# A change to a kernel

A Trainium2 kernel in raw Bass. Each change is traced through the code before it is run; then its result is given, and at the end why.

## The inputs

From the reference program:

~~~python
D_MODEL = 2048
BATCH = 1
SEQ = 512
DEPTH = 1
DEC_BATCH = 8
DEC_SEQ = 4
PAST_LEN = 4096
PAGE_SIZE = 128
D_MIX = D_MODEL
D_POOL = D_MIX // 2
POOL_WINDOWS = (2, 4, 8, 16)
POOL_GROUP = D_POOL // len(POOL_WINDOWS)
MAX_WIN = max(POOL_WINDOWS)
POOL_STATE = MAX_WIN - 1
D_SGU = D_MIX - D_POOL
SGU_HEADS = 8
SGU_HEAD_DIM = D_SGU // SGU_HEADS
CHUNK = 128
D_IN = D_POOL + 2 * D_SGU
MEM_LEN = 256
MEM_HEADS = 4
MEM_HEAD_DIM = D_MODEL // MEM_HEADS
PEER_HEADS = 8
PEER_N_KEYS = 128
PEER_N_EXPERTS = PEER_N_KEYS * PEER_N_KEYS
PEER_QUERY_DIM = 256
PEER_HALF = PEER_QUERY_DIM // 2
PEER_TOPK = 16
PEER_BLOCK = 128
ALPHA = (2.0 * DEPTH) ** 0.25
BETA = (8.0 * DEPTH) ** -0.25
LN_EPS = 1e-5
kernel_name = "hybrid_pool_sgu_peer_mem_decode_step"
_drawn_inputs = setup_inputs
def setup_inputs(seed: int = 0) -> dict:
    key = jax.random.key(seed)
    ks = jax.random.split(key, 32)
    def nrm(k, shape, scale=1.0):
        return jax.random.normal(k, shape, dtype=jnp.float32) * scale
    L, D = DEPTH, D_MODEL
    return {
        'x_prompt': nrm(ks[0], (BATCH, SEQ, D)),
        'x_sample': nrm(ks[1], (DEC_BATCH, DEC_SEQ, D)),
        'mem_prompt': nrm(ks[2], (BATCH, MEM_LEN, D)),
        'cache_pool': nrm(ks[3], (L, DEC_BATCH, POOL_STATE, D_POOL)),
        'cache_mem_k': nrm(ks[4], (L, DEC_BATCH, MEM_LEN, MEM_HEADS, MEM_HEAD_DIM)),
        'cache_mem_v': nrm(ks[5], (L, DEC_BATCH, MEM_LEN, MEM_HEADS, MEM_HEAD_DIM), BETA),
        'w_in': nrm(ks[6], (L, D, D_IN), D ** -0.5),
        'pool_w': nrm(ks[7], (L, len(POOL_WINDOWS), POOL_GROUP, POOL_GROUP), POOL_GROUP ** -0.5),
        'pool_scale': 1.0 + nrm(ks[8], (L, D_POOL), 0.02),
        'sgu_ln_g': 1.0 + nrm(ks[9], (L, D_SGU), 0.02),
        'sgu_ln_b': nrm(ks[10], (L, D_SGU), 0.02),
        'sgu_w': nrm(ks[11], (L, SGU_HEADS, CHUNK, CHUNK), CHUNK ** -0.5),
        'sgu_b': 1.0 + nrm(ks[12], (L, SGU_HEADS, CHUNK), 0.02),
        'w_out': nrm(ks[13], (L, D_MIX, D), BETA * D_MIX ** -0.5),
        'ln1_g': 1.0 + nrm(ks[14], (L, D), 0.02),
        'ln1_b': nrm(ks[15], (L, D), 0.02),
        'w_mq': nrm(ks[16], (L, D, D), D ** -0.5),
        'w_mk': nrm(ks[17], (L, D, D), D ** -0.5),
        'w_mv': nrm(ks[18], (L, D, D), BETA * D ** -0.5),
        'w_mo': nrm(ks[19], (L, D, D), BETA * D ** -0.5),
        'ln2_g': 1.0 + nrm(ks[20], (L, D), 0.02),
        'ln2_b': nrm(ks[21], (L, D), 0.02),
        'peer_wq': nrm(ks[22], (L, D, PEER_HEADS * PEER_QUERY_DIM), D ** -0.5),
        'peer_subkeys': nrm(ks[23], (L, 2, PEER_N_KEYS, PEER_HALF), PEER_HALF ** -0.5),
        'peer_u': nrm(ks[24], (L, PEER_N_EXPERTS, D), D ** -0.5),
        'peer_v': nrm(ks[25], (L, PEER_N_EXPERTS, D), BETA),
        'ln3_g': 1.0 + nrm(ks[26], (L, D), 0.02),
        'ln3_b': nrm(ks[27], (L, D), 0.02),
    }
def setup_inputs(seed=0):
    import zlib
    import numpy as np
    out = dict(_drawn_inputs(seed))
    spreads = {}
    factors = {'sgu_ln_g': 7.86,
     'sgu_ln_b': 8.426,
     'sgu_b': 2.792,
     'ln3_g': 24.166,
     'ln3_b': 23.602,
     'pool_scale': 3.002}
    for name, (base, spread) in spreads.items():
        noise = np.random.default_rng([zlib.crc32(name.encode()), seed]).standard_normal(out[name].shape)
        drawn = base * np.exp(spread * noise) if base else spread * noise
        out[name] = __import__('jax').numpy.asarray(drawn.astype(out[name].dtype))
    for name, factor in factors.items():
        out[name] = (out[name] * factor).astype(out[name].dtype)
    return out
~~~

## The kernel

This version passes the check below. Parts that the changes do not touch are left out, as marked.

~~~python
from contextlib import ExitStack
import concourse.bass as bass
from concourse import mybir
ALU = mybir.AluOpType
ACT = mybir.ActivationFunctionType
AX = mybir.AxisListType
F32 = mybir.dt.float32
FR = mybir.dt.float32r
U32 = mybir.dt.uint32
P = 128
D = 2048
KC = D // P
# ... lines 13 to 16 left out
T = SEQ + NS
HT = T // 2
# ... lines 19 to 27 left out
PH = 8
# ... lines 29 to 32 left out
EPS = 1e-5
ASCALE = float(D // AH) ** -0.5
NEG = -3.0e38
MK0, MV0, V0, U0, A0, WO0, MQ0, MO0, WQ0, NPANEL = 0, 16, 32, 40, 48, 56, 72, 88, 104, 120
BASE = 16512
XB = KC * T * 4
H_HI, H_LO, Y_HI, Y_LO = (BASE + n * XB for n in range(4))
RAW = BASE + 4 * XB
W_HI = RAW + 2 * D * 4
W_LO = W_HI + 2 * D * 4
CST = W_LO + 2 * D * 4
TMP = CST + 2368
TOP = 229344
def program(nc, a, o):
    ctx = ExitStack()
    with ctx:
# ... lines 49 to 54 left out
        def sem(name):
            return ctx.enter_context(nc.semaphore(name))
        h_hi = at("h_hi", H_HI, [P, KC, T], FR)
        h_lo = at("h_lo", H_LO, [P, KC, T], FR)
        r = at("r", H_HI, [P, KC, T])
        y_hi = at("y_hi", Y_HI, [P, KC, T], FR)
        y_lo = at("y_lo", Y_LO, [P, KC, T], FR)
        raw = at("raw", RAW, [P, 2, KC, P])
        w_hi = at("w_hi", W_HI, [P, 2, KC, P], FR)
        w_lo = at("w_lo", W_LO, [P, 2, KC, P], FR)
        ident = at("ident", CST, [P, P])
        mean16 = at("mean16", CST + 512, [P, P])
        mean8 = at("mean8", CST + 1024, [P, P])
        ln_g = at("ln_g", CST + 1536, [P, 3, KC])
        ln_b = at("ln_b", CST + 1728, [P, 3, KC])
# ... lines 70 to 74 left out
        mu = at("mu", TMP, [P, 2, HT])
        rs = at("rs", TMP + 2176, [P, 2, HT])
        sq = at("sq", TMP + 2 * 2176, [P, 2, 2, HT])
        yt = at("yt", TMP + 4 * 2176, [P, 2, T])
        ya = at("ya", TMP + 6 * 2176, [P, 2, T])
        pp = [ctx.enter_context(nc.psum_tensor(f"pp{i}", [P, 2, 512], F32)) for i in range(2)]
        pt = [ctx.enter_context(nc.psum_tensor(f"pt{i}", [P, 512], F32)) for i in range(2)]
        pl = ctx.enter_context(nc.psum_tensor("pl", [P, 2, 512], F32))
# ... lines 83 to 93 left out
        lo_ready = sem("lo_ready")
        panel_done = sem("panel_done")
        evacuated = sem("evacuated")
# ... lines 97 to 106 left out
        nsem = {"mu": sem("norm_mu"),
                "mu_out": sem("norm_mu_out"),
                "xc": sem("norm_xc"),
                "sq": sem("norm_sq"),
                "var": sem("norm_var"),
                "veps": sem("norm_veps"),
                "std": sem("norm_std"),
                "yt": sem("norm_yt"),
# ... lines 115 to 120 stand in the diff
            def wait(self, eng, name, count):
                before = self.k if name in ("mu", "mu_out", "veps", "std") else self.base
                if name == "hi":
                    before -= 8 if self.k else 0
                eng.wait_ge(nsem[name], before + count)
        sgu_norm, norm1, norm2, norm3 = Norm(0, 0, 8), Norm(1, 8, 16), Norm(2, 24, 16), Norm(3, 40, 16)
        block = ctx.enter_context(nc.Block())
        def pe_panel(pe, u, x_hi, x_lo, first=False, n=T):
            s = u[1]
            pe.wait_ge(lo_ready, u[0] + 1)
            if not first:
                pe.wait_ge(evacuated, u[0] - 1)
            parts = [(0, 0, HT), (1, HT, T)] if n == T else [(0, 0, n)]
            for k in range(KC):
                for w, x in ((w_hi, x_hi), (w_hi, x_lo), (w_lo, x_hi)):
                    for b, t0, t1 in parts:
                        last = nc.tensor.matmul(pp[s][:, b, 0:t1 - t0], w[:, s, k, :], x[:, k, t0:t1],
                                                start=(k == 0 and w is w_hi and x is x_hi),
                                                stop=(k == KC - 1 and w is w_lo))
            last.then_inc(panel_done, 1)
        def act_split(act, u, first=False):
            s = u[1]
            act.wait_ge(raw_in[s], u[2])
            if not first:
                act.wait_ge(panel_done, u[0] - 1)
            nc.scalar.activation(w_hi[:, s], raw[:, s], ACT.Copy).then_inc(hi_ready, 1)
        def dve_split(dve, u):
            s = u[1]
            dve.wait_ge(hi_ready, u[0] + 1)
            nc.vector.tensor_tensor(w_lo[:, s], raw[:, s], w_hi[:, s].bitcast(F32),
                                    ALU.subtract).then_inc(lo_ready, 1)
        def num(u):
            return (u, u % 2, 16 * (u // 2 + 1))
        def in_loop(u0, i, d):
            half = (u0 + d) // 2
            return (i * 2 + (u0 + d), d % 2, i * 16 + 16 * (half + 1))
        def pairs(eng, u0, n, body, skip_first=0, skip_last=0, issued=0):
            for c in range(issued, skip_first):
                body(num(u0 + c), c)
            if n - skip_first - skip_last >= 2:
                assert skip_first % 2 == 0
                with eng.Fori(skip_first // 2, (n - skip_last) // 2) as i:
                    for d in range(2):
                        body(in_loop(u0, i, d), i * 2 + d)
            for c in range(n - skip_last, n):
                body(num(u0 + c), c)
        def act_norm(act, nm, gain, bias, buf, hi_out=None, after=None):
            nm.wait(act, "mu", 1)
            nc.scalar.activation(mu[:, :, :], pl[:, :, 0:HT], ACT.Copy).then_inc(nsem["mu_out"], 1)
            for c in range(nm.n):
                nm.wait(act, "xc", c + 1)
                if c >= 2:
# ... lines 173 to 178 stand in the diff
                if c < nm.n:
                    nm.wait(act, "yt", c + 1)
                    if c >= 2:
                        nm.wait(act, "used", c - 1)
                    nc.scalar.activation(ya[:, c % 2, :], yt[:, c % 2, :], ACT.Identity,
                                         scale=gain[:, c:c + 1], bias=bias[:, c:c + 1]).then_inc(nsem["ya"], 1)
                if hi_out is not None and c >= 1:
                    nm.wait(act, "ya", c)
                    nc.scalar.activation(hi_out[:, c - 1, :], ya[:, (c - 1) % 2, :], ACT.Copy).then_inc(nsem["hi"], 1)
                if after is not None:
                    after(c)
        def flat(x):
            return x.rearrange("p b t -> p (b t)")
        def dve_norm(dve, nm, buf, lo_out=None, hi=None, after=None):
            nm.wait(dve, "mu_out", 1)
            for c in range(nm.n):
# ... lines 195 to 200 stand in the diff
            for c in range(nm.n + 2):
# ... lines 202 to 207 stand in the diff
                    nm.wait(dve, "hi", c)
                    nc.vector.tensor_tensor(lo_out[:, c - 1, :], ya[:, (c - 1) % 2, :],
# ... lines 210 to 215 stand in the diff
        row_tiles = [(a["mem_prompt"][0, t * P:(t + 1) * P, :], P, mem_hi, mem_lo, t * P) for t in range(MT)] + \
                    [(a["x_prompt"][0, t * P:(t + 1) * P, :], P, h_hi, h_lo, t * P) for t in range(NT)] + \
                    [(a["x_sample"].rearrange("b s d -> (b s) d"), NS, h_hi, h_lo, SEQ)]
        NG = KC // 4
        def row_views(m, part):
            _, rn, hi, lo, t0 = row_tiles[m // NG]
            g = m % NG
            ps = pt[m % 2][:, :].rearrange("p (q t) -> p q t", q=4)[:, :, 0:rn]
            return ps, (hi, lo)[part][:, 4 * g:4 * g + 4, t0:t0 + rn]
# ... lines 225 to 359 left out
        def _(sp):
# ... lines 361 to 418 left out
            def v_load(q, slot=0):
                for j in range(2):
                    sp.dma_start(vslot[slot][1][:, j, :], vv[q, j]).then_inc(v_in[j], 16)
# ... lines 422 to 427 left out
            sp.wait_ge(lo_ready, NPANEL)
# ... lines 429 to 482 left out
        def _(pe):
            mm, turn = nc.tensor.matmul, nc.tensor.transpose
# ... lines 485 to 500 left out
            def kv_turn(u, c, first=False):
                pe.wait_ge(evacuated, u[0] + 1)
# ... lines 503 to 507 left out
            pe_panel(pe, num(0), mem_hi, mem_lo, first=True, n=MEM)
            pe_panel(pe, num(1), mem_hi, mem_lo, first=True, n=MEM)
            kv_turn(num(0), 0, first=True)
            pe_panel(pe, num(2), mem_hi, mem_lo, n=MEM)
            kv_turn(num(1), 0, first=True)
            with pe.Fori(1, V0 // 2 - 1) as i:
                for d in range(2):
                    pe_panel(pe, in_loop(0, i, d + 1), mem_hi, mem_lo, n=MEM)
                    kv_turn(in_loop(0, i, d), 0)
# ... lines 517 to 528 stand in the diff
                sums_of(u0, 0, start=True)
                with pe.Fori(1, n // 2) as i:
                    for d in range(2):
                        pe_panel(pe, in_loop(u0, i, d), x_hi, x_lo)
                        sums_of(i * 2 + (u0 + d - 1), i * 2 + (d - 1))
                sums_of(u0 + n - 1, n - 1, stop=True).then_inc(nsem["mu"], 1)
            def variance(nm):
                nm.wait(pe, "mu_out", 1)
# ... lines 537 to 543 stand in the diff
            for h in range(SH):
                if h >= 2:
                    pe.wait_ge(ws_cp, h - 1)
                else:
                    pe.wait_ge(kvn_ready, V0)
                turn(pt[h % 2][:, 0:P], ws_n[:, h, :], ident[:, :]).then_inc(ws_tr, 1)
            summed(V0, 8, h_hi, h_lo, vt, sgu_norm)
            variance(sgu_norm)
            pe.wait_ge(ws_ready, 1)
            pe.wait_ge(ws_sin, 16 * DB)
            for h in range(SH + 1):
                if h < SH:
                    sgu_norm.wait(pe, "ya", h + 1)
# ... lines 557 to 560 left out
                    turn(pt[1][0:NS, 0:P], ya[:, h % 2, SEQ:T], ident[:, :]).then_inc(nsem["used"], 1)
                if h >= 1:
# ... lines 563 to 568 left out
                    mm(pp[k % 2][:, 1, 0:NS], vns[:, k, :], ws_s[:, k, :], start=True, stop=True).then_inc(s_done, 1)
# ... lines 570 to 572 left out
            for g in range(4):
                pe_panel(pe, num(A0 + 2 * g), h_hi, h_lo)
                pe_panel(pe, num(A0 + 2 * g + 1), h_hi, h_lo)
                pe.wait_ge(evacuated, A0 + 2 * g + 2)
# ... lines 577 to 586 left out
                for c in range(2):
                    for b in range(2):
                        out = pl[:, b, 0:HT] if c == 0 else pt[b][:, 0:HT]
                        for k in range(2):
                            last = mm(out, pw[:, k, c * P:(c + 1) * P], dp[:, k, b * HT:(b + 1) * HT],
                                      start=(k == 0), stop=(k == 1))
# ... lines 593 to 602 stand in the diff
                if n < DB * AH:
                    b, h = n // AH, n % AH
                    if h == 0:
                        pe.wait_ge(kv_in[b % 2], 16 * (b // 2 + 1))
                    if n >= 1:
                        pe.wait_ge(kr_a, n)
                        pe.wait_ge(kr_d, n)
                    for c in range(4):
                        for m in range(MT):
                            last = turn(pt[c // 2][:, (c % 2) * MEM + m * P:(c % 2) * MEM + (m + 1) * P],
# ... lines 613 to 638 left out
            for n in range(AH * NT + 2):
# ... lines 640 to 647 left out
                if n >= 2:
# ... lines 649 to 656 left out
                    if t == NT - 1:
                        pe.wait_ge(ps_pt, k + 1)
                        pe.wait_ge(vp_in, 16)
                        for c in range(4):
                            m0 = 4 * h + c
                            if m0 == 0:
                                pe.wait_ge(so_lo, 1)
                            if m0 >= 2:
                                pe.wait_ge(po_lo, m0 - 1)
                            for m in range(MT):
                                last = mm(pl[:, m0 % 2, :], vp[:, m, m0 * P:(m0 + 1) * P], ptt[:, h % 2, m, :],
# ... lines 668 to 680 stand in the diff
                if not first:
                    pe.wait_ge(sc_out, u - WQ0)
# ... lines 683 to 690 stand in the diff
                    pe_panel(pe, in_loop(WQ0, i, d), h_hi, h_lo)
                    select_scores(i * 2 + (WQ0 + d - 1), (d + 1) % 2)
            select_scores(NPANEL - 1, 1)
            def turn_rows(q, j, g, dst):
                if g == 0:
                    pe.wait_ge(u_in[j], q * 16 + 16)
                if not (isinstance(q, int) and q == 0 and j == 0 and g < 2):
# ... lines 698 to 729 left out
            pe.wait_ge(sc_out, 2 * PH)
            for g in range(4):
                turn_rows(0, 0, g, pl[:, g % 2, :])
            pe.wait_ge(evacuated, NPANEL)
# ... lines 734 to 739 left out
            for x in range(3):
# ... lines 741 to 745 left out
                turn(pt[1][:, 0:NS], src[0:NS, NT, :], ident[0:NS, 0:NS]).then_inc(ijt_done, 1)
# ... lines 747 to 794 left out
            last.then_inc(nsem["mu"], 1)
            norm3.wait(pe, "mu_out", 1)
            for c in range(KC):
                norm3.wait(pe, "sq", c + 1)
                for b in range(2):
                    last = mm(pl[:, b, 0:HT], mean16[:, :], sq[:, c % 2, b, :], start=(c == 0), stop=(c == KC - 1))
                last.then_inc(nsem["var"], 1)
            for c in range(KC):
                norm3.wait(pe, "ya", c + 1)
# ... lines 804 to 808 left out
                turn(pp[c % 2][0:NS, 1, 0:P], ya[:, c % 2, SEQ:T], ident[:, :]).then_inc(nsem["used"], 1)
        @block.scalar
        def _(act):
            f = nc.scalar.activation
            def next_split(u):
                if isinstance(u[0], int):
                    act_split(act, num(u[0] + 1), first=u[0] + 1 < 2)
                else:
                    v = u[0] + 1
                    act_split(act, (v, 1 - u[1], u[2] + 16 * u[1]))
            def panel(use, split=True):
                def body(u, c):
                    if split:
                        next_split(u)
                    act.wait_ge(panel_done, u[0] + 1)
                    use(u, c)
                return body
            for m in range(NG * len(row_tiles)):
                act.wait_ge(tr_done, m + 1)
                ps, hi = row_views(m, 0)
                f(hi, ps, ACT.Copy).then_inc(tr_hi, 1)
            act_split(act, num(0), first=True)
            for k in range(2):
                def kv_use(u, c, k=k):
# ... lines 833 to 836 left out
                    f(kvt[:, u[1], :], pp[u[1]][:, 0, 0:MEM], ACT.Copy).then_inc(evacuated, 1)
                pairs(act, k * 16, 16, panel(kv_use), skip_first=2)
            def vt_use(u, c):
                f(vt[:, c, :].rearrange("p (b t) -> p b t", b=2), pp[u[1]][:, :, 0:HT],
                  ACT.Gelu_apprx_tanh).then_inc(evacuated, 1)
            act.wait_ge(kvn_ready, V0)
            for h in range(SH):
                act.wait_ge(ws_tr, h + 1)
                f(ws_t[:, h, :], pt[h % 2][:, 0:P], ACT.Copy).then_inc(ws_cp, 1)
# ... lines 846 to 850 left out
            def u_use(u, c):
                if not isinstance(u[0], int) or c >= 2:
                    act.wait_ge(y_ready, c - 1)
                f(ug[:, u[1], :].rearrange("p (b t) -> p b t", b=2), pp[u[1]][:, :, 0:HT],
                  ACT.Gelu_apprx_tanh).then_inc(evacuated, 1)
                act.wait_ge(y_ready, c + 1)
                f(y_hi[:, c + SH, :], yf[:, u[1], :], ACT.Copy).then_inc(ysp_hi, 1)
            act.wait_ge(st_ready, SH)
            pairs(act, U0, 8, panel(u_use), skip_first=2)
            for g in range(4):
                for c in range(2):
                    def a_use(u, _, c=c):
# ... lines 863 to 866 left out
                        f(dp[:, c, :].rearrange("p (b t) -> p b t", b=2), pp[u[1]][:, :, 0:HT], ACT.Copy)\
                            .then_inc(evacuated, 1)
# ... lines 869 to 882 left out
                for c in range(2):
                    if c == 0:
                        f(yp[:, 0, :].rearrange("p (b t) -> p b t", b=2), pl[:, :, 0:HT], ACT.Copy,
                          scale=pscale[:, 2 * g:2 * g + 1]).then_inc(yp_ready, 1)
                    else:
                        for b in range(2):
                            last = f(yp[:, 1, b * HT:(b + 1) * HT], pt[b][:, 0:HT], ACT.Copy,
                                     scale=pscale[:, 2 * g + 1:2 * g + 2])
                        last.then_inc(yp_ready, 1)
# ... lines 892 to 902 stand in the diff
            for n in range(DB * AH):
                act.wait_ge(kr_tr, n + 1)
                if n >= 3:
                    act.wait_ge(ks_done, n - 2)
                f(kr[:, n % 3, 0:2, :], pt[0][:, :].rearrange("p (c m) -> p c m", c=2), ACT.Copy).then_inc(kr_a, 1)
            act.wait_ge(ss_max, 1)
            for h in range(AH):
                f(ssm[:, h, :], pp[h // 2][0:NS, h % 2, 0:MEM], ACT.Exp, bias=smx[:, 1, h:h + 1], scale=ASCALE,
                  accum_out=smx[:, 2, h:h + 1]).then_inc(ss_exp, 1)
            act.wait_ge(ss_tr, 1)
            f(pts[:, :, :], pt[0][:, 0:AH * MT * NS].rearrange("p (m t) -> p m t", t=NS), ACT.Copy).then_inc(ss_pt, 1)
            act.wait_ge(sv_done, DB)
            f(y_hi[:, :, SEQ:T], pl[:, 0, :].rearrange("p (c t) -> p c t", c=KC), ACT.Copy).then_inc(so_hi, 1)
            for n in range(AH * NT + 2):
# ... lines 917 to 922 left out
                if n >= 2:
# ... lines 924 to 928 left out
                    f(ptt[:, h % 2, :, t * P:(t + 1) * P], pt[k % 2][:, 0:MEM].rearrange("p (m t) -> p m t", m=MT),
                      ACT.Copy).then_inc(ps_pt, 1)
                    if t == NT - 1:
                        for c in range(4):
                            act.wait_ge(pv_done, 4 * h + c + 1)
# ... lines 934 to 941 stand in the diff
                act.wait_ge(sc_done, c + 1)
                f(sc[:, bass.ds(c, 1), 0:NT, :].rearrange("p x t k -> p (x t) k"),
                  pl[:, 0, :].rearrange("p (t k) -> p t k", t=NT), ACT.Copy)
                f(sc[0:NS, bass.ds(c, 1), NT, :].rearrange("p x k -> p (x k)"), pl[0:NS, 1, 0:P], ACT.Copy)\
                    .then_inc(sc_out, 1)
            def wq_use(u, c):
                if not isinstance(u[0], int) or c >= 2:
                    act.wait_ge(sc_done, c - 1)
                f(q2[:, u[1], :].rearrange("p (b t) -> p b t", b=2), pp[u[1]][:, :, 0:HT], ACT.Copy).then_inc(evacuated, 1)
# ... lines 951 to 957 stand in the diff
            def rows_hi(q, j, g, src, used):
                act.wait_ge(t_done, q * 8 + (4 * j + g + 1))
                if used is not None:
                    act.wait_ge(u_done, used)
                f(ut_hi[:, j, 4 * g:4 * g + 4, :], src.rearrange("p (c i) -> p c i", c=4), ACT.Copy).then_inc(t_hi, 1)
            def ahead_gelu(q, j):
                act.wait_ge(u_done, q * 2 + (j + 1))
                if not (isinstance(q, int) and q == 0):
                    act.wait_ge(ge_stored[j], q * 16)
                f(ge2[:, j, :].rearrange("p (b t) -> p b t", b=2), pp[j][:, :, 0:HT], ACT.Gelu_apprx_tanh)\
                    .then_inc(ge_done, 1)
            def ahead_column(q, j, tile=None):
                for g in range(4):
# ... lines 971 to 974 left out
                    if tile is not None:
                        for s in range(2):
                            n, t0 = group(tile, j, g, s)
                            act.wait_ge(g_done, n + 1)
                            f(gs[:, :, bass.ds(t0, 4)].rearrange("p j t -> p t j"),
                              pt[s][:, :].rearrange("p (t j) -> p t j", t=4), ACT.Copy).then_inc(g_out, 1)
                ahead_gelu(q, j)
            act.wait_ge(panel_done, NPANEL)
# ... lines 983 to 991 left out
            for x in range(3):
                act.wait_ge(ijt_done, x + 1)
                f(ijt[:, x, 0:SEQ], pt[0][:, :], ACT.Copy)
                f(ijt[:, x, SEQ:T], pt[1][:, 0:NS], ACT.Copy).then_inc(ijt_out, 1)
            gate_columns(act, ahead_column)
            def v_split_j(q, j, slot=0):
                act.wait_ge(v_in[j], q * 16 + 16)
                f(vslot[slot][0][:, j, :], vslot[slot][1][:, j, :], ACT.Copy).then_inc(vh_done, 1)
            def p_split_hi(q, par):
                for j in range(2):
                    act.wait_ge(gm_done, q * 2 + (j + 1))
                    f(p_hi[par][:, j, :], p_f[par][:, j, :], ACT.Copy).then_inc(ph_done, 1)
# ... lines 1004 to 1024 left out
            def act_pair(q, par, more=True):
                for j in range(2):
                    v_split_j(q - 1, j)
                for j in range(2):
# ... lines 1029 to 1033 left out
                    f(p_hi[par][:, j, :], p_f[par][:, j, :], ACT.Copy).then_inc(ph_done, 1)
# ... lines 1035 to 1043 left out
            def prompt_rows(c):
                if c >= 1:
                    k = c - 1
                    norm3.wait(act, "used", c)
                    if k >= 8 and k % 4 == 0:
                        act.wait_ge(o_out[k // 4 % 2], 32)
                    f(res[:, k // 4 % 2, :, k % 4, :], pp[k % 2][:, 0, :].rearrange("p (t n) -> p t n", t=NT),
                      ACT.Copy).then_inc(o_a, 1)
            act_norm(act, norm3, ln_g[:, 2, :], ln_b[:, 2, :], r, after=prompt_rows)
        @block.vector
        def _(dve):
            tt, ts, stt, copy = (nc.vector.tensor_tensor, nc.vector.tensor_scalar,
                                 nc.vector.scalar_tensor_tensor, nc.vector.tensor_copy)
            def split_next(u):
                dve_split(dve, (u[0] + 1, 1 - u[1], None))
# ... lines 1059 to 1061 left out
            dve.drain()
            nc.vector.reciprocal(inv_n[:, :, :], inv_n[:, :, :])
            for m in range(NG * len(row_tiles)):
                dve.wait_ge(tr_hi, m + 1)
                ps, hi = row_views(m, 0)
                _, lo = row_views(m, 1)
                tt(lo, ps, hi.bitcast(F32), ALU.subtract).then_inc(tr_free, 1)
            dve_split(dve, num(0))
            def kv_copy(u):
# ... lines 1071 to 1073 left out
                copy(kvn[:, u[1]], pt[u[1]][:, 0:MEM].rearrange("p (m n) -> p m n", m=MT)).then_inc(kvn_ready, 1)
# ... lines 1075 to 1081 left out
            def gate_of_head(c):
                if 1 <= c <= SH:
                    h = c - 1
                    sgu_norm.wait(dve, "used", c)
# ... lines 1086 to 1088 left out
                    copy(vns[:, h, :], pt[1][0:NS, 0:P]).then_inc(vn_ready, 1)
                if c >= 2:
# ... lines 1091 to 1094 left out
                    tt(st[:, h, SEQ:T].rearrange("p (b i) -> p b i", b=DB),
                       pp[h % 2][:, 1, 0:NS].rearrange("p (b i) -> p b i", b=DB),
                       sgu_bias[:, h:h + 1, 0:DS].to_broadcast([P, DB, DS]), ALU.add).then_inc(st_ready, 1)
            dve.wait_ge(bias_in, 16)
            dve_norm(dve, sgu_norm, vt, after=gate_of_head)
            def u_use(u, c):
                split_next(u)
                dve.wait_ge(evacuated, u[0] + 1)
                if not isinstance(u[0], int) or c >= 2:
                    dve.wait_ge(ysp_hi, c - 1)
                tt(yf[:, u[1], :], ug[:, u[1], :], st[:, c, :], ALU.mult).then_inc(y_ready, 1)
                dve.wait_ge(ysp_hi, c + 1)
                tt(y_lo[:, c + SH, :], yf[:, u[1], :], y_hi[:, c + SH, :].bitcast(F32), ALU.subtract).then_inc(ysp_lo, 1)
            dve.drain()
            pairs(dve, U0, 8, u_use, skip_first=2)
            for g, w in enumerate(WINDOWS):
# ... lines 1111 to 1116 left out
                while step < w:
# ... lines 1118 to 1121 left out
                    dve.drain()
                    src, srcs, step, n = dst, dsts, 2 * step, n + 1
                for c in range(2):
                    stt(dp[:, c, SEQ:T].rearrange("p (b s) -> p b s", b=DB), srcs[:, c, :, 16:20], 1.0 / w,
                        es[:, c, :, 16:20], ALU.mult, ALU.subtract)
                stt(dp[:, :, 16:SEQ], src[:, :, 32:], 1.0 / w, ep[:, :, 32:], ALU.mult, ALU.subtract)
                tt(dp[:, :, 0:16], src[:, :, 16:32], inv_n[:, g:g + 1, :].to_broadcast([P, 2, 16]), ALU.mult)
                dve.drain()
                tt(dp[:, :, 0:16], dp[:, :, 0:16], ep[:, :, 16:32], ALU.subtract).then_inc(d_ready, 1)
                for c in range(2):
                    dve.wait_ge(pp_hi, 2 * g + c + 1)
                    if g == 3 and c == 1:
# ... lines 1134 to 1150 stand in the diff
            copy(qm[:, :, :].rearrange("p c (b x) -> p c b x", x=36)[:, :, :, 0:DS],
                 qt[:, :, SEQ:T].rearrange("p c (b s) -> p c b s", b=DB)).then_inc(qm_ready, 1)
            for n in range(DB * AH):
                dve.wait_ge(kr_tr, n + 1)
                if n >= 3:
                    dve.wait_ge(ks_done, n - 2)
                copy(kr[:, n % 3, 2:4, :], pt[1][:, :].rearrange("p (c m) -> p c m", c=2)).then_inc(kr_d, 1)
# ... lines 1158 to 1160 left out
            dve.drain()
            ts(smx[:, 1, :], smx[:, 0, :], -ASCALE, None, ALU.mult).then_inc(ss_max, 1)
            dve.wait_ge(ss_exp, AH)
            nc.vector.reciprocal(smx[:, 3, :], smx[:, 2, :])
            dve.drain()
# ... lines 1166 to 1169 left out
            tt(y_lo[:, :, SEQ:T], pl[:, 0, :].rearrange("p (c t) -> p c t", c=KC), y_hi[:, :, SEQ:T].bitcast(F32),
               ALU.subtract).then_inc(so_lo, 1)
            for n in range(AH * NT + 2):
                if n < AH * NT:
# ... lines 1174 to 1177 left out
                    dve.drain()
                    ts(pst[:, n % 2, 1:2], pst[:, n % 2, 0:1], -ASCALE, None, ALU.mult).then_inc(ps_max, 1)
                    dve.wait_ge(ps_exp, n + 1)
                    nc.vector.reciprocal(pst[:, n % 2, 3:4], pst[:, n % 2, 2:3])
                    dve.drain()
                    ts(pr[:, n % 2, :], pr[:, n % 2, :], pst[:, n % 2, 3:4], None, ALU.mult).then_inc(ps_p, 1)
                if n >= 2 and (n - 2) % NT == NT - 1:
                    h = (n - 2) // NT
                    for c in range(4):
                        dve.wait_ge(po_hi, 4 * h + c + 1)
                        if h == 0 and c == 0:
                            dve.wait_ge(sv_done, DB)
# ... lines 1190 to 1197 stand in the diff
                for t in range(NT1):
                    mx(best[:, t, 0:8], vals[:, t, :])
                dve.drain()
                for t in range(NT1):
                    mi(where[:, t, 0:8], best[:, t, 0:8], vals[:, t, :])
# ... lines 1203 to 1205 left out
                dve.drain()
# ... lines 1207 to 1209 left out
                dve.drain()
# ... lines 1211 to 1214 left out
            def pick(h):
# ... lines 1216 to 1219 left out
                dve.drain()
                nc.vector.tensor_single_scalar(ab_u[:, 0], fi[:, :, :], 4, ALU.logical_shift_right)
                nc.vector.tensor_single_scalar(ab_u[:, 1], fi[:, :, :], 15, ALU.bitwise_and)
                dve.drain()
                copy(ab_f[:, :], ab_u[:, :]).then_inc(fin_ready, 1)
                next_rows()
                dve.drain()
# ... lines 1227 to 1232 left out
                   ALU.is_equal).then_inc(eq_ready, 1)
            def half_list(c):
                dve.wait_ge(sc_out, c + 1)
                h, p = c // 2, c % 2
                top16(sc[:, c], sc2, sv[:, h, p], si[:, h, p])
# ... lines 1238 to 1244 stand in the diff
            def rows_lo(q, j, g, src):
                dve.wait_ge(t_hi, q * 8 + (4 * j + g + 1))
                tt(ut_lo[:, j, 4 * g:4 * g + 4, :], src.rearrange("p (c i) -> p c i", c=4),
                   ut_hi[:, j, 4 * g:4 * g + 4, :].bitcast(F32), ALU.subtract).then_inc(t_lo, 1)
            turned = [0]
            def next_rows():
                n = turned[0]
                if n < 4 * (PICK_COLS + 1):
                    rows_lo(n // 8, n // 4 % 2, n % 4, pl[:, n % 2, :])
# ... lines 1254 to 1262 left out
            dve.drain()
            gw4 = gw[:, :, :].rearrange("p t (h k) -> p (t h) k", k=TOPK)
            copy(sums[:, 0, :], gw4[:, :, 0:1].rearrange("p n k -> p (n k)"))
            dve.drain()
# ... lines 1267 to 1270 left out
            dve.drain()
            nc.vector.reciprocal(sums[:, 1, :], sums[:, 0, :])
            dve.drain()
            tt(gw4, gw4, sums[:, 1, :].rearrange("p (n k) -> p n k", k=1).to_broadcast([P, 40, TOPK]), ALU.mult)
            dve.wait_ge(pool_step, PICK_STEPS * PH)
            dve.drain()
# ... lines 1277 to 1294 left out
            def gated(q, par, j):
                if j == 0:
                    dve.wait_ge(g_in, q * 16 + 16)
                tt(p_f[par][:, j, :], p_f[par][:, j, :], g2[:, j, :], ALU.mult).then_inc(gm_done, 1)
            def p_split_lo(q, par, j):
                dve.wait_ge(ph_done, q * 2 + (j + 1))
                tt(p_lo[par][:, j, :], p_f[par][:, j, :], p_hi[par][:, j, :].bitcast(F32), ALU.subtract).then_inc(pl_done, 1)
# ... lines 1302 to 1312 left out
            def add_out(q, c):
                dve.wait_ge(vd_done, q * KC + (c + 1))
                a3 = acc[:, c, :].rearrange("p (b t) -> p b t", b=2)
                tt(a3, a3, pp[c % 2][:, :, 0:HT], ALU.add).then_inc(acc_done, 1)
# ... lines 1317 to 1365 left out
            for c in range(KC + 2):
                if c < KC:
                    tt(yt[:, c % 2, :], h_hi[:, c, :].bitcast(F32), h_lo[:, c, :].bitcast(F32), ALU.add)
                    dve.drain()
                    stt(r[:, c, :], yt[:, c % 2, :], ALPHA, acc[:, c, :], ALU.mult, ALU.add).then_inc(nsem["hi"], 1)
            def sample_rows(c):
                if 1 <= c <= KC:
                    k = c - 1
                    norm3.wait(dve, "used", c)
                    if k >= 8 and k % 4 == 0:
                        dve.wait_ge(o_out[k // 4 % 2], 32)
                    copy(ress[:, k // 4 % 2, k % 4, :], pp[k % 2][0:NS, 1, 0:P]).then_inc(o_d, 1)
            dve_norm(dve, norm3, r, after=sample_rows)
        @block.gpsimd
        def _(pool):
            g = nc.gpsimd
            g.memset(ident[:, :], 0.0).then_inc(ident_zero, 1)
            g.memset(mean16[:, :], 1.0 / D).then_inc(ident_ready, 1)
            g.memset(mean8[:, :], 1.0 / (D // 2)).then_inc(ident_ready, 1)
# ... lines 1385 to 1399 left out
            def kv_store(k):
                out = o["kv"[k]][0, 0].rearrange("(m p) h d -> p m (h d)", p=P).rearrange("p m (c n) -> p m c n", n=P)
                def body(u, c):
                    if k == 0:
                        pool.wait_ge(evacuated, u[0] + 1)
                        pool.dma_start(k_scr[c], kvt[:, u[1], :]).then_inc(kt_stored[u[1]], 16)
                    pool.wait_ge(kvn_ready, u[0] + 1)
                    pool.dma_start(out[:, :, c, :], kvn[:, u[1]]).then_inc(nat_stored[u[1]], 16)
# ... lines 1408 to 1430 left out
            for n in range(4):
# ... lines 1432 to 1434 left out
                pool.wait_ge(evacuated, A0 + 2 * n + 2)
# ... lines 1436 to 1441 left out
                cs = slice(2 * n * P, 2 * (n + 1) * P)
                pool.dma_start(o["pp"][0, 0, :, cs], an[0:STATE].rearrange("p c n -> p (c n)")).then_inc(an_out, 16)
                for b in range(DB):
                    pool.dma_start(o["ps"][0, b, STATE - DS:STATE, cs],
# ... lines 1446 to 1453 stand in the diff
            norm2.wait(pool, "used", KC)
            g.iota(iota_k[:, :], pattern=[[1, P]], base=0, channel_multiplier=0, allow_small_or_imprecise_dtypes=True)
            g.iota(iota16[:, :], pattern=[[1, TOPK]], base=0, channel_multiplier=0,
                   allow_small_or_imprecise_dtypes=True).then_inc(iota_ready, 1)
# ... lines 1458 to 1474 left out
            for h in range(PH):
# ... lines 1476 to 1479 left out
                g.tensor_tensor(cv, sv[:, h, 0].rearrange("p t (x y) -> p t x y", y=1).to_broadcast([P, NT1, TOPK, TOPK]),
                                sv[:, h, 1].rearrange("p t (x y) -> p t x y", x=1).to_broadcast([P, NT1, TOPK, TOPK]),
                                ALU.add).then_inc(cand_ready, 1)
# ... lines 1483 to 1528 left out
~~~

## The check

Each version is built for the chip and then run in the instruction-level simulator with its race detector on. The run must end, and the outputs must be finite and agree with the reference within bounds. A version can fail by a data race, a semaphore race, a deadlock, NaN or inf, wrong values, a read of memory that it has not written, or a refusal by the build. The simulator fills memory that was never written with NaN and refuses most reads of bytes that still belong to an earlier tile.

## Change 1, to the kernel above

~~~diff
--- before.py
+++ after.py
@@ -115,6 +115,8 @@
                 "ya": sem("norm_ya"),
                 "hi": sem("norm_hi"),
                 "used": sem("norm_used")}
+        shift_done, shift_out = sem("shift_done"), sem("shift_out")
+        less_mu = sem("less_mu")
         class Norm:
             def __init__(self, k, base, n):
                 self.k, self.base, self.n = k, base, n
@@ -173,6 +175,8 @@
                     nm.wait(act, "var", c - 1)
                 nc.scalar.activation(sq[:, c % 2], buf[:, c, :].rearrange("p (b t) -> p b t", b=2),
                                      ACT.Square).then_inc(nsem["sq"], 1)
+            act_apply(act, nm, gain, bias, hi_out, after)
+        def act_apply(act, nm, gain, bias, hi_out=None, after=None):
             nm.wait(act, "veps", 1)
             nc.scalar.activation(rs[:, :, :], rs[:, :, :], ACT.Sqrt).then_inc(nsem["std"], 1)
             for c in range(nm.n + 1):
@@ -195,6 +199,8 @@
                 nc.vector.tensor_tensor(buf[:, c, :], buf[:, c, :], flat(mu[:, :, :]), ALU.subtract).then_inc(nsem["xc"], 1)
             nm.wait(dve, "var", nm.n)
             nc.vector.tensor_scalar(rs[:, :, :], pl[:, :, 0:HT], EPS, None, ALU.add).then_inc(nsem["veps"], 1)
+            dve_apply(dve, nm, buf, lo_out, hi, after)
+        def dve_apply(dve, nm, buf, lo_out=None, hi=None, after=None, less=None):
             nm.wait(dve, "std", 1)
             nc.vector.reciprocal(rs[:, :, :], rs[:, :, :])
             dve.drain()
@@ -202,6 +208,8 @@
                 if c < nm.n:
                     if c >= 2:
                         nm.wait(dve, "ya", c - 1)
+                    if less is not None:
+                        dve.wait_ge(less_mu, less + c + 1)
                     nc.vector.tensor_tensor(yt[:, c % 2, :], buf[:, c, :], flat(rs[:, :, :]), ALU.mult)\
                         .then_inc(nsem["yt"], 1)
                 if lo_out is not None and 1 <= c <= nm.n:
@@ -210,6 +218,44 @@
                                             hi[:, c - 1, :].bitcast(F32), ALU.subtract).then_inc(nsem["used"], 1)
                 if after is not None:
                     after(c)
+        def act_shift(act, k):
+            act.wait_ge(shift_done, k)
+            nc.scalar.activation(mu[:, :, :], pl[:, :, 0:HT], ACT.Copy, scale=float(KC)).then_inc(shift_out, 1)
+        def act_square(act, nm, c, slot):
+            nm.wait(act, "xc", c + 1)
+            if not isinstance(c, int) or c >= 2:
+                nm.wait(act, "var", c - 1)
+            nc.scalar.activation(sq[:, slot], r[:, bass.ds(c, 1), :].rearrange("p x (b t) -> p (x b) t", b=2),
+                                 ACT.Square).then_inc(nsem["sq"], 1)
+        def act_summed(act, u0, nm, split):
+            def body(u, c):
+                split(u)
+                if isinstance(u[0], int) and c == 1:
+                    act_shift(act, nm.k)
+                elif isinstance(u[0], int) and c == 2:
+                    act_square(act, nm, 0, 0)
+                    act_square(act, nm, 1, 1)
+                elif not isinstance(u[0], int) or c >= 3:
+                    act_square(act, nm, c - 1, 1 - u[1])
+            pairs(act, u0, KC, body, skip_first=4)
+            act_square(act, nm, KC - 1, 1)
+            act_split(act, num(u0 + KC + 1))
+            nm.wait(act, "mu", 1)
+            nc.scalar.activation(mu[:, :, :], pl[:, :, 0:HT], ACT.Copy).then_inc(nsem["mu_out"], 1)
+        def dve_less_shift(nm, c):
+            nc.vector.tensor_tensor(r[:, c, :], r[:, c, :], flat(mu[:, :, :]), ALU.subtract).then_inc(nsem["xc"], 1)
+        def dve_variance(dve, nm):
+            nm.wait(dve, "mu_out", 1)
+            nm.wait(dve, "var", KC)
+            nc.vector.tensor_tensor(rs[:, :, :], mu[:, :, :], mu[:, :, :], ALU.mult)
+            dve.drain()
+            for b in range(2):
+                last = nc.vector.scalar_tensor_tensor(rs[:, b, :], pt[b][:, 0:HT], EPS, rs[:, b, :], ALU.add, ALU.subtract)
+            last.then_inc(nsem["veps"], 1)
+        def pool_less_mean(pool, nm):
+            nm.wait(pool, "mu_out", 1)
+            for c in range(KC):
+                nc.gpsimd.tensor_tensor(r[:, c, :], r[:, c, :], flat(mu[:, :, :]), ALU.subtract).then_inc(less_mu, 1)
         mem_hi = at("mem_hi", Y_HI, [P, KC, MEM], FR)
         mem_lo = at("mem_lo", Y_HI + KC * MEM * 4, [P, KC, MEM], FR)
         rows = at("rows", Y_LO, [P, 3, D])
@@ -517,12 +563,50 @@
             pe_panel(pe, num(V0 - 1), mem_hi, mem_lo, n=MEM)
             kv_turn(num(V0 - 2), 0)
             kv_turn(num(V0 - 1), 0)
+            def squared(u0, nm):
+                def stats(c, slot, start=False, stop=False):
+                    nm.wait(pe, "sq", c + 1)
+                    for b in range(2):
+                        mm(pl[:, b, 0:HT], mean16[:, :], r[:, c, b * HT:(b + 1) * HT], start=start, stop=stop)
+                    for b in range(2):
+                        last = mm(pt[b][:, 0:HT], mean16[:, :], sq[:, slot, b, :], start=start, stop=stop)
+                        if stop and b == 0:
+                            last.then_inc(nsem["mu"], 1)
+                    last.then_inc(nsem["var"], 1)
+                for c in range(2):
+                    pe_panel(pe, num(u0 + c), y_hi, y_lo)
+                pe.wait_ge(evacuated, u0 + 1)
+                for b in range(2):
+                    last = mm(pl[:, b, 0:HT], mean16[:, :], r[:, 0, b * HT:(b + 1) * HT], start=True, stop=True)
+                last.then_inc(shift_done, 1)
+                pe_panel(pe, num(u0 + 2), y_hi, y_lo)
+                stats(0, 0, start=True)
+                stats(1, 1)
+                pe_panel(pe, num(u0 + 3), y_hi, y_lo)
+                stats(2, 0)
+                with pe.Fori(2, KC // 2) as i:
+                    for d in range(2):
+                        pe_panel(pe, in_loop(u0, i, d), y_hi, y_lo)
+                        stats(i * 2 + (d - 1), 1 - d)
+                stats(KC - 1, 1, stop=True)
+            def first_two(u0, nm):
+                pe.wait_ge(lo_ready, u0 + 2)
+                pe.wait_ge(evacuated, u0)
+                for k in range(KC):
+                    nm.wait(pe, "used", k + 1)
+                    for s in range(2):
+                        for w, x in ((w_hi, h_hi), (w_hi, h_lo), (w_lo, h_hi)):
+                            for b in range(2):
+                                last = mm(pp[s][:, b, 0:HT], w[:, s, k, :], x[:, k, b * HT:(b + 1) * HT],
+                                          start=(k == 0 and w is w_hi and x is h_hi),
+                                          stop=(k == KC - 1 and w is w_lo))
+                        if k == KC - 1:
+                            last.then_inc(panel_done, 1)
             def summed(u0, n, x_hi, x_lo, buf, nm):
                 def sums_of(u, c, start=False, stop=False):
                     pe.wait_ge(evacuated, u + 1)
                     for b in range(2):
-                        last = mm(pl[:, b, 0:HT], (mean16 if n == 16 else mean8)[:, :],
-                                  buf[:, c, b * HT:(b + 1) * HT], start=start, stop=stop)
+                        last = mm(pl[:, b, 0:HT], mean8[:, :], buf[:, c, b * HT:(b + 1) * HT], start=start, stop=stop)
                     return last
                 pe_panel(pe, num(u0), x_hi, x_lo)
                 pe_panel(pe, num(u0 + 1), x_hi, x_lo)
@@ -537,7 +621,7 @@
                 for c in range(nm.n):
                     nm.wait(pe, "sq", c + 1)
                     for b in range(2):
-                        last = mm(pl[:, b, 0:HT], (mean16 if nm.n == 16 else mean8)[:, :], sq[:, c % 2, b, :],
+                        last = mm(pl[:, b, 0:HT], mean8[:, :], sq[:, c % 2, b, :],
                                   start=(c == 0), stop=(c == nm.n - 1))
                     last.then_inc(nsem["var"], 1)
             pe.wait_ge(ws_in, 16)
@@ -593,10 +677,9 @@
                 last.then_inc(pm_done, 1)
             pe.wait_ge(pp_lo, 8)
             pe.wait_ge(ysp_lo, 8)
-            summed(WO0, 16, y_hi, y_lo, r, norm1)
-            variance(norm1)
-            norm1.wait(pe, "used", KC)
-            pairs(pe, MQ0, 16, lambda u, c: pe_panel(pe, u, h_hi, h_lo))
+            squared(WO0, norm1)
+            first_two(MQ0, norm1)
+            pairs(pe, MQ0, 16, lambda u, c: pe_panel(pe, u, h_hi, h_lo), skip_first=2, issued=2)
             pe.wait_ge(qm_ready, 1)
             pe.wait_ge(evacuated, MO0)
             for n in range(DB * AH + 1):
@@ -668,13 +751,12 @@
                                           start=(m == 0), stop=(m == MT - 1))
                             last.then_inc(pv_done, 1)
             pe.wait_ge(po_lo, KC)
-            summed(MO0, 16, y_hi, y_lo, r, norm2)
-            variance(norm2)
+            squared(MO0, norm2)
+            first_two(WQ0, norm2)
             pe.wait_ge(sub_in, 16)
             for p in range(2):
                 last = turn(pt[0][:, p * P:(p + 1) * P], sub_n[:, p, :], ident[:, :])
             last.then_inc(sub_tr, 1)
-            norm2.wait(pe, "used", KC)
             pe.wait_ge(sub_cp, 1)
             def select_scores(u, s, first=False):
                 pe.wait_ge(evacuated, u + 1)
@@ -683,8 +765,6 @@
                 for t in range(NT):
                     mm(pl[:, 0, t * P:(t + 1) * P], q2[:, s, t * P:(t + 1) * P], sub_t[:, s, :], start=True, stop=True)
                 mm(pl[0:NS, 1, 0:P], q2[:, s, SEQ:T], sub_t[:, s, :], start=True, stop=True).then_inc(sc_done, 1)
-            pe_panel(pe, num(WQ0), h_hi, h_lo)
-            pe_panel(pe, num(WQ0 + 1), h_hi, h_lo)
             select_scores(WQ0, 0, first=True)
             with pe.Fori(1, 8) as i:
                 for d in range(2):
@@ -892,11 +972,12 @@
                 for c in range(2):
                     act.wait_ge(yp_ready, 2 * g + c + 1)
                     f(y_hi[:, 2 * g + c, :], yp[:, c, :], ACT.Copy).then_inc(pp_hi, 1)
-            pairs(act, WO0, 16, lambda u, c: next_split(u))
-            act_norm(act, norm1, ln_g[:, 0, :], ln_b[:, 0, :], r, h_hi)
+            act_summed(act, WO0, norm1, next_split)
+            act_apply(act, norm1, ln_g[:, 0, :], ln_b[:, 0, :], h_hi)
             def q_use(u, c):
                 f(qt[:, c, :].rearrange("p (b t) -> p b t", b=2), pp[u[1]][:, :, 0:HT], ACT.Copy).then_inc(evacuated, 1)
-            pairs(act, MQ0, 14, panel(q_use))
+            panel(q_use, split=False)(num(MQ0), 0)
+            pairs(act, MQ0, 14, panel(q_use), skip_first=2, issued=1)
             panel(q_use)(num(MQ0 + 14), 14)
             panel(q_use, split=False)(num(MQ0 + 15), 15)
             act.wait_ge(qm_ready, 1)
@@ -934,8 +1015,8 @@
                             f(y_hi[:, 4 * h + c, 0:SEQ], pl[:, c % 2, :], ACT.Copy).then_inc(po_hi, 1)
             act.wait_ge(pv_done, KC)
             act_split(act, num(MO0))
-            pairs(act, MO0, 16, lambda u, c: next_split(u))
-            act_norm(act, norm2, ln_g[:, 1, :], ln_b[:, 1, :], r, h_hi)
+            act_summed(act, MO0, norm2, next_split)
+            act_apply(act, norm2, ln_g[:, 1, :], ln_b[:, 1, :], h_hi)
             act.wait_ge(sub_tr, 1)
             f(sub_t[:, :, :], pt[0][:, 0:2 * P].rearrange("p (c n) -> p c n", c=2), ACT.Copy).then_inc(sub_cp, 1)
             def scores_out(c):
@@ -951,7 +1032,8 @@
                 if not isinstance(u[0], int) or c >= 1:
                     scores_out(c - 1)
             act.wait_ge(sc_zero, 1)
-            pairs(act, WQ0, 14, panel(wq_use), skip_first=2)
+            panel(wq_use, split=False)(num(WQ0), 0)
+            pairs(act, WQ0, 14, panel(wq_use), skip_first=2, issued=1)
             panel(wq_use)(num(NPANEL - 2), 14)
             panel(wq_use, split=False)(num(NPANEL - 1), 15)
             scores_out(15)
@@ -1134,17 +1216,27 @@
                         dve.wait_ge(pm_done, 4)
                     tt(y_lo[:, 2 * g + c, :], yp[:, c, :], y_hi[:, 2 * g + c, :].bitcast(F32), ALU.subtract)\
                         .then_inc(pp_lo, 1)
-            def residual(u, c, free=None):
+            def residual(nm, u, c):
                 split_next(u)
                 dve.wait_ge(panel_done, u[0] + 1)
                 tt(yt[:, u[1], :], h_hi[:, c, :].bitcast(F32), h_lo[:, c, :].bitcast(F32), ALU.add)
                 dve.drain()
                 stt(r[:, c, :].rearrange("p (b t) -> p b t", b=2), yt[:, u[1], :].rearrange("p (b t) -> p b t", b=2),
                     ALPHA, pp[u[1]][:, :, 0:HT], ALU.mult, ALU.add).then_inc(evacuated, 1)
+                dve.drain()
+                if isinstance(u[0], int) and c == 1:
+                    dve.wait_ge(shift_out, nm.k)
+                    dve_less_shift(nm, 0)
+                if not isinstance(u[0], int) or c >= 1:
+                    dve_less_shift(nm, c)
+            def residual_norm(u0, nm, less):
+                pairs(dve, u0, KC, lambda u, c: residual(nm, u, c), skip_first=2)
+                dve_split(dve, num(u0 + KC + 1))
+                dve_variance(dve, nm)
+                dve_apply(dve, nm, r, h_lo, h_hi, less=less)
             dve.drain()
-            pairs(dve, WO0, 16, residual)
-            dve_norm(dve, norm1, r, h_lo, h_hi)
-            pairs(dve, MQ0, 14, lambda u, c: split_next(u))
+            residual_norm(WO0, norm1, 0)
+            pairs(dve, MQ0, 14, lambda u, c: split_next(u), skip_first=2, issued=1)
             split_next(num(MQ0 + 14))
             dve.wait_ge(qm_zero, 1)
             dve.wait_ge(evacuated, MO0)
@@ -1190,8 +1282,7 @@
                         tt(y_lo[:, 4 * h + c, 0:SEQ], pl[:, c % 2, :], y_hi[:, 4 * h + c, 0:SEQ].bitcast(F32),
                            ALU.subtract).then_inc(po_lo, 1)
             dve_split(dve, num(MO0))
-            pairs(dve, MO0, 16, residual)
-            dve_norm(dve, norm2, r, h_lo, h_hi)
+            residual_norm(MO0, norm2, KC)
             mx, mi, mr = nc.vector.max, nc.vector.max_index, nc.vector.match_replace
             NT1 = NT + 1
             def top16(vals, spare, best, where, between=lambda: None):
@@ -1238,7 +1329,7 @@
                 dve.drain()
                 copy(sif[:, h, p], si[:, h, p]).then_inc(sif_ready, 1)
             for c in range(2 * PH):
-                if c < 2 * PH - 1:
+                if 1 <= c < 2 * PH - 1:
                     split_next(num(WQ0 + c))
                 if c >= 2:
                     half_list(c - 2)
@@ -1446,8 +1537,10 @@
                                    an[STATE + DS * b:STATE + DS * (b + 1)].rearrange("p c n -> p (c n)"))\
                         .then_inc(an_out, 16)
             pool.wait_ge(an_out, 16 * 4 * (DB + 1))
+            pool_less_mean(pool, norm1)
             pool.wait_ge(panel_done, MO0)
             g.memset(qm[:, :, :], 0.0).then_inc(qm_zero, 1)
+            pool_less_mean(pool, norm2)
             pool.wait_ge(panel_done, WQ0)
             pool.dma_start(sub_n[:, :, :], a["peer_subkeys"][0].rearrange("s k d -> k s d")).then_inc(sub_in, 16)
             g.memset(sc[:, :, NT, :], 0.0).then_inc(sc_zero, 1)
~~~

### Trace

1. Hunks in diff order.
- New semaphores `shift_done`, `shift_out`, `less_mu`.
- `act_norm` and `dve_norm` are cut in two; the tails become `act_apply` and `dve_apply`, the latter with an optional `less_mu` wait.
- New helpers: `act_shift`, `act_square`, `act_summed`, `dve_less_shift`, `dve_variance`, `pool_less_mean` (buffers `mu`, `sq`, `rs`, `r`; PSUM `pl`, `pt`).
- PE: new `squared` and `first_two`; `summed` and `variance` now use `mean8` only.
- PE call sites for norm1 and norm2; the first two MQ and WQ panels move into `first_two`.
- ACT and DVE call sites, with `skip_first=2, issued=1`; the WQ split loop starts at c = 1.
- `residual` shifts `r`; Pool gets two calls of `pool_less_mean`.

2. Algebra. `act_shift` stores KC times the `mean16` product of chunk 0. That is 16/2048 times a sum over 128 partitions, the mean of chunk 0. Every chunk then loses that shift. The stats give m = E[x'] in `pl` and E[x'²] in `pt`. `dve_variance` forms `(pt + EPS) - mu*mu`, which is var + EPS, and `act_apply` takes its square root. Pool subtracts m from x'. Mean and variance come out right, and the shift keeps cancellation small.

3. Start of `squared`, u0 = 56. PE runs panels 56 and 57, waits `evacuated` 57, and multiplies `r[:, 0]` into `pl`. Does anything it needs sit behind `shift_out`? DVE at c = 0 splits 57, waits `panel_done` 57 and increments `evacuated` to 57. At c = 1 it splits 58, writes r[1], and only then waits `shift_out` 1. ACT at c = 1 splits 58 after `panel_done` 57, then waits `shift_done` 1. PE reaches the shift matmul with no wait on those. No cycle.

4. Next trips. PE panel 58 needs `lo_ready` 59, given before DVE's shift wait, and `evacuated` 57. `stats(0)` and `stats(1)` need `sq` 1 and 2 above base; ACT does both at c = 2, after `act_split` 59 on `panel_done` 58. They need `xc` 1 and 2, both from DVE c = 1. Panel 59 needs `lo_ready` 60, from DVE c = 2. `stats(2)` needs ACT c = 3, whose split of 60 waits `panel_done` 59 before its square waits `var` 1, already given.
Middle trip i = 2, d = 0: panel 60, then `stats(3, 1)`. ACT c = 4 splits 61 after `panel_done` 60 (panel 59), then squares chunk 3 into slot 1-0 = 1 after `var` 2. Both were met. At d = 1 it is chunk 4 in slot 0. Slots agree.

5. End of the loop. ACT c = 15 splits 72 and squares 14; the tail squares 15 in slot 1 and splits 73 after `panel_done` 72. DVE c = 15 splits 72, shifts r[15], then `dve_split(num(73))` waits for that ACT split. ACT's square 15 needs only `xc` 16, already issued. PE's `stats(15)` follows. No cycle. The SP loads for raw panel 73 are left out, so their waits cannot be followed.

6. Can the shift matmul's `pl` be overwritten before ACT reads it? `stats(0)` starts a new group in `pl` only after `sq` 1, which follows `xc` 1, which follows `shift_out`. Closed. The accumulations live in pl's two banks, `pt[0]` and `pt[1]`, apart from `pp`; the Trainium skill's PSUM page says a start clears the bits of its own bank only, so interleaving the four with the panels is sound.

7. Earlier users of `pt` and `pl`. For norm1, the pool mixing outputs are read by ACT into `yp`, then `yp_ready`, `pp_hi`, `pp_lo` 8, which PE awaits. For norm2, PE awaits `ps_pt` and `po_lo` KC. Afterwards the `sub_n` turn writes `pt[0]`, which DVE read in `dve_variance`; `first_two` awaits `used` 16, later on DVE. Closed.

8. `mu` is incremented on the `pt[0]` matmul while the `pt[1]` one still runs. ACT then reads `pl`, other banks, and the TensorE page has matmuls complete in program order, so both `pl` results are in. DVE reads `pt` after `var` KC. Is ACT overwriting the shift in `mu` while DVE reads it? `sq` 16 came after `xc` 16, DVE's last shift. Closed.

9. `r` aliases `h_hi`. Pool writes r[c] after `mu_out`, which follows PE's last read of `r` and all squares. DVE multiplies r[c] after `less_mu`, 1..16 for norm1 and 17..32 for norm2. ACT writes `h_hi[c]` only after `ya`, itself after `yt`. `first_two` reads chunk k after `used` k+1, meaning both halves are stored. Pool's operands are all SBUF, which it may use.

10. Counts. Norm1 has k = 1, base 8; norm2 k = 2, base 24. Each pass gives one `mu`, `mu_out`, `veps`, `std`, and 16 of `xc`, `sq`, `var`, so norm3's base 40 still holds. `shift_done` 1 and 2 match k. The waits add an integer to a loop expression in `Norm.wait`; a refusal of that order is not something the printed lines show.

11. `first_two`: u0 = 72 needs `lo_ready` 74, which step 5 gives, and `evacuated` 72. Slots 0 and 1 hold panels 72 and 73. `panel_done` rises to 73 then 74, in order. ACT drains 72 without a split, then c = 1 splits 74 after `panel_done` 73. DVE: c = 1 splits 74, the loop 75..86, the last line 87. Each panel is split once. For WQ0 = 104, DVE c = 1..14 splits 106..119; ACT c = 1 splits 106, the loop to 118, the next line 119. Complete.

12. Pool order. Could Pool sit behind something PE gives only after norm2? It waits `panel_done` 88, clears `qm`, then `mu_out` of norm2, then `panel_done` 104, already met, then `sub_n` and `sc_zero`. PE waits `sub_in` after `first_two`, ACT waits `sc_zero` after `act_apply`; neither is needed by norm2. Closed. Norm1's Pool work waits only for `an_out`, from DMAs whose visible waits are earlier.

13. Same-engine hazards on DVE. After the `stt` into `r` comes `dve.drain()` before the in-place subtract; after `mu*mu` a drain before `rs` is reread. One PSUM input each, as the PSUM page requires. `rs`, `mu` and `sq` are now written earlier than before; which other tensors share the TMP bytes is left out. `yt` next to them was already written from the first residual.

14. Weighing. No fault was met. The riskiest new access is Pool's in-place write of `r[:, c, :]` against PE and ACT reads and DVE's multiply; `nm.wait(pool, "mu_out", 1)` and `dve.wait_ge(less_mu, less + c + 1)` close it. Remaining doubt is in omitted aliases of `mu` and `sq`, and SP's load order. A pass is forecast.

Verdict before the run: it passes the check (chance of passing: 80 in 100).

### Result

The version passed the check.

## Why change 1 passed

A near version deadlocked:

~~~text
DeadlockException: Deadlock detected!
simulate(): machine quiescent with 43 timeline(s) still parked — deadlock:
  core 0 I-13314: parked on SemWait { wait: SyncWait { sync_type: semaphore, id: 129, ant_name: Some("norm_sq"), wait_mode: sem_ge_imm, wait_value: Some(43), wait_reg: None }, receive_overhead_ns: 29 }
  core 0 I-16066: parked on SemWait { wait: SyncWait { sync_type: semaphore, id: 130, ant_name: Some("norm_var"), wait_mode: sem_ge_imm, wait_value: Some(41), wait_reg: None }, receive_overhead_ns: 8 }
[cut]
~~~

From that version to this one:

~~~diff
--- before.py
+++ after.py
@@ -247,4 +247,5 @@
         def dve_variance(dve, nm):
             nm.wait(dve, "mu_out", 1)
+            nm.wait(dve, "var", KC)
             nc.vector.tensor_tensor(rs[:, :, :], mu[:, :, :], mu[:, :, :], ALU.mult)
             dve.drain()
@@ -570,5 +571,7 @@
                     for b in range(2):
                         last = mm(pt[b][:, 0:HT], mean16[:, :], sq[:, slot, b, :], start=start, stop=stop)
-                    last.then_inc(nsem["mu"] if stop else nsem["var"], 1)
+                        if stop and b == 0:
+                            last.then_inc(nsem["mu"], 1)
+                    last.then_inc(nsem["var"], 1)
                 for c in range(2):
                     pe_panel(pe, num(u0 + c), y_hi, y_lo)
~~~

It could most easily have broken in the count of `norm_var`. The code decides it: `Norm(1, 8, 16)`, `Norm(2, 24, 16)` and `Norm(3, 40, 16)` fix absolute bases, so each 16-chunk norm must raise `var` exactly 16 times. `last.then_inc(nsem["var"], 1)` now runs on every `stats` call, the last included, so norm3 starts at 8 + 16 + 16 = 40.

The near version used `nsem["mu"] if stop else nsem["var"]`: 15 per pass, so norm3 started at 38. Norm2, one short, only waited for one more earlier chunk. Norm3, two short, could not go on. `act_norm` at c = 2 waits `var` 40 + 1 = 41, which then needs three variance products; the third waits `sq` 40 + 3 = 43, which is that same square. The message shows these two waits, `norm_var` 41 and `norm_sq` 43.

Moving `mu` to the `pt[0]` product means `mu_out` no longer covers `pt[1]`. `nm.wait(dve, "var", KC)` covers it before `dve_variance` reads `pt`; what its absence would do is not run.

On a chip. No chip run of this version is shown, and a pass in the simulator leaves that open.

The trace in hindsight. The forecast was right. Step 10 decided it: 16 of `var` per pass, so base 40 holds; step 8 adds `var` KC before `pt` is read.

Step 5 is false in "needs only `xc` 16": `act_square` at c = 15 also waits `var` 14 above base. That comes from `stats(13)`, which PE issues before panel 71, so no cycle follows. Step 12 is false in "waits only for `an_out`": `pool_less_mean` also begins with `nm.wait(pool, "mu_out", 1)`, as step 9 says. Norm1's `mu_out` is given before anything waits on `less_mu`, so no cycle follows there either.

Steps 5, 12 and 13 leaned on left-out lines: SP's loads, the `an_out` waits, and aliases of `mu`, `rs` and `sq`. The pass settles these doubts for the simulator, and that step 10's mixed loop expressions build.

To carry over. When a change re-routes one increment of a semaphore whose waits use fixed cumulative bases, total its increments per phase and test them against the next phases' bases; a shortfall of one may stop only a later phase.
